# A change to a kernel

A Trainium2 kernel in raw Bass. Each change is traced through the code before it is run; then its result is given, and at the end why.

## The inputs

From the reference program:

~~~python
D_MODEL = 2048
BATCH = 1
SEQ = 512
DEPTH = 1
CTX_LEN = 256
GRID_W = 64
EPS = 1e-6
MIX_W = D_MODEL
HY_W = D_MODEL // 4
MLA_HEADS = 8
MLA_DN = 128
MLA_DR = 64
MLA_DV = 128
MLA_W = MLA_HEADS * MLA_DV
Q_RANK = D_MODEL // 4
KV_RANK = D_MODEL // 8
POOL_W = D_MODEL // 4
POOL_WINDOWS = (2, 4, 8, 16)
N_POOL_GROUPS = len(POOL_WINDOWS)
POOL_GROUP = POOL_W // N_POOL_GROUPS
SHORT_CONV = 3
FILTER_EMB = 33
FILTER_BANDS = (FILTER_EMB - 1) // 2
FILTER_HIDDEN = 64
DECAY_TARGET = 1e-2
FAST_DECAY = 0.3
SLOW_DECAY = 1.5
ROPE_BASE = 10000.0
Q_BLOCK = 128
ATTN_SCALE = (MLA_DN + MLA_DR) ** -0.5
OFF_HY = 0
OFF_HY_G = OFF_HY + 3 * HY_W
OFF_Q = OFF_HY_G + HY_W
OFF_KV = OFF_Q + Q_RANK
OFF_KR = OFF_KV + KV_RANK
OFF_MLA_G = OFF_KR + MLA_DR
OFF_POOL = OFF_MLA_G + MLA_W
OFF_POOL_G = OFF_POOL + POOL_W
N_IN = OFF_POOL_G + POOL_W
kernel_name = "hybrid_hyena_mla_pool_prefix_dit"
~~~

The reference program's inputs, by name, type and shape:

~~~text
x: float32 [1, 512, 2048]
c: float32 [1, 2048]
ctx: float32 [1, 256, 2048]
c_ctx: float32 [2048]
norm_g: float32 [1, 2048]
w_ada: float32 [1, 2048, 6144]
b_ada: float32 [1, 6144]
w_in: float32 [1, 2048, 4928]
hy_conv_w: float32 [1, 3, 1536]
hy_conv_b: float32 [1, 1536]
hf_w1: float32 [1, 33, 64]
hf_b1: float32 [1, 64]
hf_freq: float32 [1, 64]
hf_w2: float32 [1, 64, 64]
hf_b2: float32 [1, 64]
hf_w3: float32 [1, 64, 2048]
hy_bias: float32 [1, 2, 512]
q_norm_g: float32 [1, 512]
w_uq: float32 [1, 512, 1536]
kv_norm_g: float32 [1, 256]
w_ukv: float32 [1, 256, 2048]
w_pool: float32 [1, 4, 128, 128]
pool_scale: float32 [1, 512]
w_out: float32 [1, 2048, 2048]
final_norm_g: float32 [2048]
~~~

## The kernel

This version passes the check below. Parts that the changes do not touch are left out, as marked.

~~~python
import math
from contextlib import ExitStack
import numpy as np
import concourse.bass as bass
from concourse import mybir
F32 = mybir.dt.float32
F32R = mybir.dt.float32r
ALU = mybir.AluOpType
ACT = mybir.ActivationFunctionType
AX = mybir.AxisListType
P = 128
D = 2048
KT = D // P
L = 512
LC = 256
LK = L + LC
EPS = 1e-6
HEADS, DN, DR, DV = 8, 128, 64, 128
SCALE = (DN + DR) ** -0.5
HF = L // 2
P_BSH, P_BSC, P_BG, P_NG = 0, 16, 32, 48
P_CW, P_CB, P_HB, P_QG, P_KG, P_PS = 64, 100, 112, 120, 124, 126
N_PAR = 130
T_V, T_X1, T_X2, T_POOL, T_Q = 1, 5, 9, 13, 17
U_KV = 21 * L
U_COLS = U_KV + 3 * LK
A_TILES = 5
B_GROUPS = 17
CH = 4
KW = 4
# ... lines 31 to 33 left out
def project(nc, mem, t):
    par, U, UG, gcol = mem["par"], mem["U"], mem["UG"], mem["gcol"]
    with ExitStack() as ctx:
        def alloc(name, cols, dt=F32):
            return ctx.enter_context(nc.sbuf_tensor(name, [P, cols], dt))
        def sem(name):
            return ctx.enter_context(nc.semaphore(name))
# ... lines 41 to 56 stand in the diff
            return raw[:, bass.ts(k, LC)]
        def ada_ring(s):
            return U[:, 3 * L + s * 4096:3 * L + (s + 1) * 4096]
        def wa_raw(s):
# ... lines 61 to 68 stand in the diff
        ada_in = [sem(f"ada_in{s}") for s in range(2)]
# ... lines 70 to 185 stand in the diff
                if k >= 2:
                    eng.wait_ge(sum_done, k - 1)
# ... lines 188 to 306 stand in the diff
                if k == 0:
                    eng.tensor_copy(rstd[:], tmp[:, 0:LK]).then_inc(sum_done, 1)
# ... lines 309 to 384 stand in the diff
                for n, (w, x) in enumerate(((a, hh), (a, hl), (b, hh))):
                    mm = eng.matmul(ps[i][:], w, x, start=first and n == 0, stop=last and n == 2)
                if i >= 2:
                    o = ps[5 + (i - 2) // 2][:, (i % 2) * LC:(i % 2 + 1) * LC]
# ... lines 389 to 428 stand in the diff
                    for k in range(CH):
# ... lines 430 to 461 stand in the diff
    ident, ones = mem["ident"], mem["ones"]
    with ExitStack() as ctx:
        def alloc(name, cols, dt=F32):
            return ctx.enter_context(nc.sbuf_tensor(name, [P, cols], dt))
        def sem(name):
            return ctx.enter_context(nc.semaphore(name))
# ... lines 468 to 471 left out
        Z = alloc("z_spec", 8 * L)
# ... lines 473 to 477 left out
        ps = [ctx.enter_context(nc.psum_tensor(f"ph{i}", [P, 512], F32)) for i in range(8)]
# ... lines 479 to 497 left out
        silu_done, centre, conv_done = sem("gate_silu"), sem("centre_tap"), sem("conv_done")
# ... lines 499 to 507 left out
        block = ctx.enter_context(nc.Block())
        @block.sync
        def _(eng):
            eng.dma_start(hf[0:64, :], t["hf"]).then_inc(hf_in, 16)
            eng.dma_start(T[0:33, 0:L], t["feats"]).then_inc(feat_in, 16)
            eng.dma_start(K[:, 0:4096], t["tables"]).then_inc(tab_in, 16)
            for o in range(2):
                if o:
                    eng.wait_ge(g_lo_done, 4)
                    eng.wait_ge(g_lo_pool, 4)
                eng.dma_start(Z[:, 0:5 * L], t["decay"]).then_inc(dec_in, 16)
                eng.dma_start(Z[0:64, 5 * L:7 * L], t["w3"][o, :, :]).then_inc(dec_in, 16)
        @block.gpsimd
        def _(eng):
            steps = [0]
            def link(ins):
                steps[0] += 1
                ins.then_inc(pool_step, 1)
# ... lines 526 to 539 left out
            eng.tensor_tensor(fwd_lo[:], K[:, 0:2048], fwd_hi[:], ALU.subtract).then_inc(tab_lo, 1)
            eng.wait_ge(tab_hi, 2)
            eng.tensor_tensor(inv_lo[:], K[:, 2048:4096], inv_hi[:], ALU.subtract).then_inc(tab_lo, 1)
            for i in range(4, 10):
                conv(i)
            for o in range(2):
                for l in range(4 * o):
                    eng.wait_ge(taps_sq, 4 * o + l + 1)
                    sq = squares_of(l)
                    eng.tensor_tensor(sq[:, 0:L], sq[:, 0:L], sq[:, L:2 * L], ALU.add).then_inc(sq_sum, 1)
                for hf_ in range(2):
# ... lines 551 to 561 left out
                    eng.tensor_tensor(s, s, ta, ALU.add).then_inc(mirror_done, 1)
                    eng.wait_ge(mirror_done, n + 1)
                    for g in (2, 3):
                        eng.wait_ge(g_sum, 4 * n + g + 1)
                        eng.wait_ge(g_hi_done, 4 * n + g + 1)
                        src = (tmp(1), zz[3])[g - 2]
                        eng.tensor_tensor(halves(g_lo, 2 * g, hf_), as2(src), halves(g_hi, 2 * g, hf_), ALU.subtract).then_inc(g_lo_pool, 1)
        @block.scalar
        def _(eng):
            def turned(o, half):
                for b in range(2):
                    eng.wait_ge(tr_done, 2 * (2 * o + half) + b + 1)
                    dst = zt_hi[:, 2 * b * L:(2 * b + 2) * L].rearrange("p (t c) -> p t c", t=2)[:, :, half * 256:(half + 1) * 256]
                    eng.activation(dst, as2(ps[4 + 2 * half + b][:]), ACT.Copy).then_inc(zt_hi_done, 1)
            def centre_tap(i):
                eng.activation(u(i), u(i + 1), ACT.Identity, bias=par[:, P_CB + i:P_CB + i + 1],
                               scale=par[:, P_CW + 12 + i:P_CW + 13 + i]).then_inc(centre, 1)
# ... lines 579 to 591 left out
            for o in range(2):
# ... lines 593 to 616 left out
                for hf_ in range(2):
# ... lines 618 to 629 left out
                    for g in range(4):
                        eng.wait_ge(g_sum, 4 * n + g + 1)
                        src = (tmp(0), Z[:, (4 * hf_ + 2) * L:(4 * hf_ + 3) * L], tmp(1), Z[:, (4 * hf_ + 3) * L:(4 * hf_ + 4) * L])[g]
# ... lines 633 to 856 left out
def attend(nc, mem, t):
    par, U, UG, ident, ones, eps = (mem[n] for n in ("par", "U", "UG", "ident", "ones", "eps"))
    with ExitStack() as ctx:
        def alloc(name, cols, dt=F32):
            return ctx.enter_context(nc.sbuf_tensor(name, [P, cols], dt))
        def sem(name):
            return ctx.enter_context(nc.semaphore(name))
# ... lines 864 to 866 left out
        w_hi, w_lo = alloc("wh_hi", 2560, F32R), alloc("wh_lo", 2560, F32R)
# ... lines 868 to 873 left out
        psum = ctx.enter_context(nc.psum_tensor("pa", [P, 8, 512], F32))
        ps = [psum[:, i, :] for i in range(8)]
# ... lines 876 to 881 left out
        raw = U[:, T_Q * L:T_Q * L + 2560]
# ... lines 883 to 898 left out
        block = ctx.enter_context(nc.Block())
        SQ = [(q_t(i), L) for i in range(4)] + [(kv_t(i), LK) for i in range(2)]
        @block.sync
        def _(eng):
            for dst, n in ((rope_c, "rope_c"), (rope_s, "rope_s"), (swap[:], "swap"), (wp[:], "w_pool"), (edge[:], "edge")):
                eng.dma_start(dst, t[n]).then_inc(tab_in, 16)
            def load(p, early=False):
                if early:
                    eng.wait_ge(nrm_lo, 6)
                else:
                    eng.wait_ge(wh_lo, 2 * p)
                eng.dma_start(raw, t["w_heads"][bass.ds(p, 1), :, :].rearrange("a p n -> p (a n)")).then_inc(w_in, 16)
            load(0, True)
            with eng.Fori(1, 4) as p:
                load(p)
# ... lines 914 to 982 left out
                def cut(n):
                    eng.wait_ge(t_mm, 8 * p + n + 1)
                    if n == 4:
                        eng.wait_ge(pv_mm, 2 * p + 1)
                    o = (n % 4) * P
                    eng.activation(pt_hi[:].rearrange("p (k q) -> p k q", k=6)[:, :, o:o + P],
                                   psum[:, 4:6, :].rearrange("p a b -> p (a b)")[:, 0:LK].rearrange("p (k q) -> p k q", k=6),
                                   ACT.Copy).then_inc(pt_hi_done, 1)
# ... lines 991 to 1069 left out
                def cut(n):
                    eng.wait_ge(pt_hi_done, 8 * p + n + 1)
                    o = (n % 4) * P
                    lo, hi = (z[:].rearrange("p (k q) -> p k q", k=6)[:, :, o:o + P] for z in (pt_lo, pt_hi))
                    eng.tensor_tensor(lo, psum[:, 4:6, :].rearrange("p a b -> p (a b)")[:, 0:LK].rearrange("p (k q) -> p k q", k=6),
                                      hi, ALU.subtract).then_inc(pt_lo_done, 1)
# ... lines 1076 to 1201 left out
def emit(nc, mem, t, out):
    gcol, UG, ident, ones, eps = (mem[n] for n in ("gcol", "UG", "ident", "ones", "eps"))
    with ExitStack() as ctx:
        def alloc(name, cols, dt=F32):
            return ctx.enter_context(nc.sbuf_tensor(name, [P, cols], dt))
        def sem(name):
            return ctx.enter_context(nc.semaphore(name))
        m_hi, m_lo = alloc("m_hi", KT * L, F32R), alloc("m_lo", KT * L, F32R)
        raw = alloc("wo_raw", 2 * 2048)
        w_hi, w_lo = alloc("wo_hi", 2 * 2048, F32R), alloc("wo_lo", 2 * 2048, F32R)
        gate = alloc("gate_rows", D)
        gain = UG[:, 6144:8192]
        y = alloc("y", 4 * D)
        tmp = alloc("out_tmp", L)
        ss, rs = alloc("row_sums", 16), alloc("row_scale", 8)
        psum = ctx.enter_context(nc.psum_tensor("po", [P, 8, 512], F32))
        x_in, gain_in = sem("x_rows_in"), sem("gain_in")
        w_in = [sem(f"wo_in{s}") for s in range(2)]
        mix_hi, mix_lo, diag_done, gate_mm, gate_out = sem("mix_hi"), sem("mix_lo"), sem("diag_done"), sem("gate_rows_mm"), sem("gate_out")
        wo_hi, wo_lo, wo_mm, mm_done = sem("wo_hi_done"), sem("wo_lo_done"), sem("wo_mm"), sem("wo_bank_mm")
        scaled, y_done, sq_done, root_done, fin_done, stored = (sem("out_scaled"), sem("y_done_o"), sem("sq_done_o"), sem("root_done_o"),
                                                                sem("fin_done"), sem("stored"))
        row_sum, row_scale = sem("row_sum"), sem("row_scale_done")
        block = ctx.enter_context(nc.Block())
        @block.sync
        def _(eng):
            for n in range(16):
                s = n % 2
                if n >= 2:
                    eng.wait_ge(wo_lo, n - 1)
                eng.dma_start(raw[:, s * 2048:(s + 1) * 2048], t["w_out"][n, :, :]).then_inc(w_in[s], 16)
                if n == 1:
                    for i in range(4):
                        eng.dma_start(y[:, i * D:(i + 1) * D], t["x"][i * P:(i + 1) * P, :]).then_inc(x_in, 16)
                if n == 4:
                    eng.wait_ge(mix_lo, 16)
                    eng.dma_start(gain, t["gain"].to_broadcast([P, D])).then_inc(gain_in, 16)
            for i in range(4):
                eng.wait_ge(fin_done, i + 1)
                eng.dma_start(out[i * P:(i + 1) * P, :], y[:, i * D:(i + 1) * D]).then_inc(stored, 16)
            eng.wait_ge(stored, 64)
        @block.scalar
        def _(eng):
# ... lines 1245 to 1273 left out
            for tok in range(4):
                squares(3, tok)
                eng.wait_ge(row_sum, tok + 1)
                eng.activation(rs[:, 2 * tok:2 * tok + 1], rs[:, 2 * tok:2 * tok + 1], ACT.Sqrt, bias=eps[:, 0:1], scale=1.0 / D).then_inc(root_done, 1)
        @block.vector
        def _(eng):
            def mixed(i):
                eng.wait_ge(mix_hi, i + 1)
                eng.tensor_tensor(m_lo[:, i * L:(i + 1) * L], UG[:, i * L:(i + 1) * L], m_hi[:, i * L:(i + 1) * L], ALU.subtract).then_inc(mix_lo, 1)
            def low(n):
                s = n % 2
                eng.wait_ge(wo_hi, n + 1)
                eng.tensor_tensor(w_lo[:, s * 2048:(s + 1) * 2048], raw[:, s * 2048:(s + 1) * 2048],
                                  w_hi[:, s * 2048:(s + 1) * 2048], ALU.subtract).then_inc(wo_lo, 1)
            for i in range(16):
                if i >= 4:
                    eng.wait_ge(gate_mm, i - 3)
                eng.tensor_scalar(tmp[:, (i % 4) * P:(i % 4 + 1) * P], ident[:], gcol[:, i:i + 1], None, ALU.mult).then_inc(diag_done, 1)
# ... lines 1292 to 1299 left out
            eng.wait_ge(gate_mm, 16)
            eng.tensor_copy(gate[:].rearrange("p (a b) -> p a b", a=4), psum[:, 4:8, :]).then_inc(gate_out, 1)
            eng.wait_ge(gate_out, 1)
            eng.wait_ge(x_in, 64)
            def residual(b, tok):
# ... lines 1305 to 1308 left out
                eng.tensor_tensor(bank, bank, gate[:, b * L:(b + 1) * L], ALU.mult).then_inc(scaled, 1)
                eng.wait_ge(scaled, n + 1)
                eng.tensor_tensor(yy, bank, yy, ALU.add).then_inc(y_done, 1)
# ... lines 1312 to 1317 left out
            for tok in range(4):
# ... lines 1319 to 1321 left out
                eng.tensor_reduce(r[:, 0:1], ss[:, 4 * tok:4 * tok + 4], AX.X, ALU.add).then_inc(row_sum, 1)
# ... lines 1323 to 1328 left out
        def _(eng):
            for i in range(16):
                eng.wait_ge(diag_done, i + 1)
                eng.matmul(psum[:, 4 + i // 4, (i % 4) * P:(i % 4 + 1) * P], ones[:], tmp[:, (i % 4) * P:(i % 4 + 1) * P],
                           start=True, stop=True).then_inc(gate_mm, 1)
            for b in range(4):
# ... lines 1335 to 1338 left out
                for c in range(4):
# ... lines 1340 to 1342 left out
                    for tok in range(4):
                        for k in range(4):
                            kk = 4 * c + k
                            if b == 0 and tok == 0:
                                eng.wait_ge(mix_lo, kk + 1)
                            x, w = kk * L + tok * P, s * 2048 + k * L
                            for m, (a, v) in enumerate(((m_hi, w_hi), (m_hi, w_lo), (m_lo, w_hi))):
                                mm = eng.matmul(psum[:, 4 * (b % 2) + tok, :], a[:, x:x + P], v[:, w:w + L],
                                                start=(kk == 0 and m == 0), stop=(kk == 15 and m == 2))
                        if c == 3:
                            mm.then_inc(mm_done, 1)
                    if c < 3:
                        mm.then_inc(wo_mm, 1)
OUT, RET = [L, D], (1, L, D)
def build(nc, t, out):
    with ExitStack() as ctx:
        def alloc(name, cols):
            return ctx.enter_context(nc.sbuf_tensor(name, [P, cols], F32))
        mem = {n: alloc(n, c) for n, c in (("par", N_PAR), ("gcol", 16), ("ident", P), ("ones", P), ("eps", 1), ("UG", KT * L))}
        with nc.sbuf_tensor("U", [P, U_COLS], F32) as U:
# ... lines 1363 to 1367 left out
def layout(inputs):
    f = {n: np.asarray(a) for n, a in inputs.items()}
    def cols(a, n):
        return np.ascontiguousarray(a.reshape(n, P).T)
    w_ada, b_ada, w_in = f["w_ada"][0], f["b_ada"][0], f["w_in"][0]
    par = np.concatenate([
        cols(b_ada[:D], 16), cols(b_ada[D:2 * D], 16), cols(b_ada[2 * D:], 16), cols(f["norm_g"][0], 16),
        cols(f["hy_conv_w"][0], 36), cols(f["hy_conv_b"][0], 12), cols(f["hy_bias"][0], 8),
        cols(f["q_norm_g"][0], 4), cols(f["kv_norm_g"][0], 2), cols(f["pool_scale"][0], 4)], axis=1)
    o_hg, o_q, o_kv, o_kr, o_mg, o_pool, o_pg = 1536, 2048, 2560, 2816, 2880, 3904, 4416
    def tile(o):
        return w_in[:, o:o + P]
    k_rope = w_in[:, o_kr:o_kr + DR]
    first = [tile(0), tile(P), tile(o_kv), tile(o_kv + P), np.concatenate([k_rope, k_rope], axis=1)]
    rest = ([tile(i * P) for i in range(2, 12)] + [tile(o_pool + i * P) for i in range(4)]
            + [tile(o_q + i * P) for i in range(4)] + [tile(o_hg + i * P) for i in range(4)]
            + [tile(o_mg + i * P) for i in range(8)] + [tile(o_pg + i * P) for i in range(4)])
# ... lines 1385 to 1391 stand in the diff
                            + [m.T[i * P:(i + 1) * P] for m in waves for i in range(2)], axis=1)
    f32 = np.float32
    order = np.concatenate([np.arange(0, L, 2), np.arange(1, L, 2)])
    tt = np.linspace(0.0, 1.0, L, dtype=f32)[:, None]
    wpos = f32(2.0 * math.pi / L) * np.arange(L, dtype=f32)[:, None]
    bands = np.linspace(1e-4, 15, 16, dtype=f32)[None, :]
    feats = np.concatenate([tt, np.cos(bands * wpos), -np.sin(bands * wpos)], axis=1).astype(f32)[order]
    deltas = np.abs(np.linspace(math.log(1e-2) / 1.5, math.log(1e-2) / 0.3, L, dtype=f32))
    decay = np.exp(-tt * deltas).astype(f32)[order].reshape(4, P, L)
# ... lines 1401 to 1405 left out
    inv = (f32(10000.0) ** (-np.arange(16, dtype=f32) / f32(16))).astype(f32)
# ... lines 1407 to 1416 left out
        edge[g] = 2 * h / (np.minimum(at + h, L) - np.maximum(at - h, 0))
    uq = f["w_uq"][0].reshape(4, P, 4, 2, DN + DR)
    uq = np.concatenate([uq[..., 0, :DN], uq[..., 1, :DN], uq[..., 0, DN:], uq[..., 1, DN:]], axis=-1)
    ukv = f["w_ukv"][0].reshape(2, P, 4, 2, DN + DV)
    ukv = np.concatenate([ukv[..., 0, :DN], ukv[..., 1, :DN], ukv[..., 0, DN:], ukv[..., 1, DN:]], axis=-1)
# ... lines 1422 to 1428 stand in the diff
        "x": np.ascontiguousarray(f["x"][0]), "gain": f["final_norm_g"].reshape(1, D),
        "w_out": np.ascontiguousarray(f["w_out"][0].reshape(4, 4, P, 4, L).transpose(3, 0, 2, 1, 4)).reshape(16, P, 4 * L),
        "tables": tables.astype(f32),
        "feats": np.ascontiguousarray(feats.T),
        "decay": np.ascontiguousarray(np.concatenate([*decay, back], axis=1)),
        "hf": hf,
        "w3": np.ascontiguousarray(f["hf_w3"][0].reshape(64, 2, 1024).transpose(1, 0, 2)),
        "ident": np.eye(P, dtype=f32),
        "cond": np.stack([cols(f["c"], KT), cols(f["c_ctx"], KT)], axis=2).reshape(P, 2 * KT),
        "par": par,
# ... lines 1439 to 1445 stand in the diff
def kernel(**inputs):
    import concourse.bacc as _bacc
    from concourse.bass_utils import run_bass_kernel_spmd as _run
    arrays = layout(inputs)
    nc = _bacc.Bacc("TRN2", target_bir_lowering=False, num_devices=1)
    t = {n: nc.dram_tensor(f"in_{n}_dram", a.shape, mybir.dt.from_np(a.dtype), kind="ExternalInput").ap()
# ... lines 1452 to 1455 left out
    return r.results[0]["out_dram"].reshape(RET)
~~~

## The check

Each version is built for the chip and then run in the instruction-level simulator with its race detector on. The run must end, and the outputs must be finite and agree with the reference within bounds. A version can fail by a data race, a semaphore race, a deadlock, NaN or inf, wrong values, a read of memory that it has not written, or a refusal by the build. The simulator fills memory that was never written with NaN and refuses most reads of bytes that still belong to an earlier tile.

## Change 1, to the kernel above

~~~diff
--- before.py
+++ after.py
@@ -41,16 +41,21 @@
         h_hi, h_lo = alloc("h_hi", KT * L, F32R), alloc("h_lo", KT * L, F32R)
         raw = alloc("w_raw", KW * CH * 256)
         w_hi, w_lo = alloc("w_hi", 2 * CH * 256, F32R), alloc("w_lo", 2 * CH * 256, F32R)
-        wa_hi, wa_lo = alloc("wa_hi", 2 * A_TILES * P, F32R), alloc("wa_lo", 2 * A_TILES * P, F32R)
-        c_hi, c_lo = alloc("hc_hi", 2 * LC, F32R), alloc("hc_lo", 2 * LC, F32R)
-        tmp = alloc("h_tmp", 2 * LK)
-        rstd = alloc("rstd", LK)
-        cond, silu_c, parts = alloc("cond", 2 * KT), alloc("silu_c", 2 * KT), alloc("silu_parts", 4 * KT, F32R)
-        mod, mod1 = alloc("mod", 2 * 4), alloc("mod1", 2 * 2)
+        cond, silu_c, spread = alloc("cond", 2 * KT), alloc("silu_c", 2 * KT), alloc("silu_spread", 32 * KT)
+        mod, mod1 = alloc("mod", 4 * KT), alloc("mod1", 2 * KT)
         rows, comb = alloc("mod_rows", 256), alloc("comb", 2)
         ones, eps = mem["ones"], mem["eps"]
         ps = [ctx.enter_context(nc.psum_tensor(f"pp{i}", [P, 512], F32)) for i in range(8)]
         AW = A_TILES * P
+        early = ExitStack()
+        def alloc_early(name, cols, dt=F32):
+            return early.enter_context(nc.sbuf_tensor(name, [P, cols], dt))
+        wa_hi, wa_lo = alloc_early("wa_hi", 2 * AW, F32R), alloc_early("wa_lo", 2 * AW, F32R)
+        c_hi, c_lo = alloc_early("hc_hi", 2 * LC, F32R), alloc_early("hc_lo", 2 * LC, F32R)
+        tmp = alloc_early("h_tmp", 2 * LK)
+        rstd = alloc_early("rstd", LK)
+        early.close()
+        gate_raw = alloc("w_gate_raw", 4096)
         def x_tile(k):
             return UG[:, bass.ts(k, L)]
         def c_tile(k):
@@ -61,8 +66,6 @@
             return U[:, s * AW:(s + 1) * AW]
         def lane(x, s, n=1024, pitch=1024):
             return x[:, s * pitch:s * pitch + n]
-        gate_raw = tmp[:, 0:1024]
-        gate_hi, gate_lo = wa_hi[:, 0:1024], wa_lo[:, 0:1024]
         x_in = [sem(f"x_in{i}") for i in range(4)]
         c_in = [sem(f"c_in{i}") for i in range(2)]
         par_in, cond_in, const = sem("par_in"), sem("cond_in"), sem("const")
@@ -70,116 +73,83 @@
         wa_in = [sem(f"wa_in{s}") for s in range(2)]
         wb_in = [sem(f"wb_in{s}") for s in range(KW)]
         gate_in = sem("gate_in")
-        silu_done, parts_done = sem("silu_done"), sem("silu_parts_done")
+        silu_done, spread_done = sem("silu_done"), sem("silu_spread_done")
         sq_done, sum_done = sem("sq_done"), sem("sum_done")
         total_done, root_done, rstd_done = sem("total_done"), sem("root_done"), sem("rstd_done")
-        ada_hi_done, ada_lo_done, ada_mm = sem("ada_hi_done"), sem("ada_lo_done"), sem("ada_mm")
-        rows_done, comb_mm = sem("rows_done"), sem("comb_mm")
-        mod_done, scaled = sem("mod_done"), sem("scaled")
+        ada_mm, rows_done, comb_mm = sem("ada_mm"), sem("rows_done"), sem("comb_mm")
+        mod_done, mod_step, mod_scale, scaled = sem("mod_done"), sem("mod_step"), sem("mod_scale"), sem("scaled")
         h_hi_done, h_lo_done = sem("h_hi_done"), sem("h_lo_done")
         wa_hi_done, wa_lo_done = sem("wa_hi_done"), sem("wa_lo_done")
         mmA_done, evA_done = sem("mmA_done"), sem("evA_done")
         wb_hi_done, wb_lo_done = sem("wb_hi_done"), sem("wb_lo_done")
         ev_done, mmc_done = sem("ev_done"), sem("mmc_done")
-        gate_hi_done, gate_lo_done, gate_mm = sem("gate_hi_done"), sem("gate_lo_done"), sem("gate_mm")
-        gate_rows, gate_comb, gate_done = sem("gate_rows_out"), sem("gate_comb"), sem("gate_done")
-        dve_step = sem("dve_step_p")
-        def bodies(eng, body):
-            body(0, 0)
-            with eng.Fori(0, 6) as i:
-                body(2 * i + 1, 1)
-                body(2 * i + 2, 0)
-            body(13, 1)
-            body(14, 0)
-            body(15, 1)
-        def has(j, ahead):
-            return not isinstance(j, int) or j + ahead < KT
+        gate_mm, gate_rows, gate_comb, gate_done = sem("gate_mm"), sem("gate_rows_out"), sem("gate_comb"), sem("gate_done")
         block = ctx.enter_context(nc.Block())
         @block.sync
         def _(eng):
             eng.dma_start(cond[:], t["cond"]).then_inc(cond_in, 16)
-            def load(j, s, early=False):
-                if not early:
-                    eng.wait_ge(ada_lo_done, 4 * j - 4)
-                eng.dma_start(ada_ring(s), t["w_ada"][bass.ds(j, 1), :, :].rearrange("a p n -> p (a n)")).then_inc(ada_in[s], 16)
-                if not early:
-                    eng.wait_ge(wa_lo_done, j - 1)
-                eng.dma_start(wa_raw(s), t["wa"][bass.ds(j, 1), :, :].rearrange("a p n -> p (a n)")).then_inc(wa_in[s], 16)
-            load(0, 0, True)
-            eng.dma_start(par[:], t["par"]).then_inc(par_in, 16)
-            eng.dma_start(mem["ident"][:], t["ident"]).then_inc(par_in, 16)
-            eng.dma_start(comb[0:4, :], t["comb"]).then_inc(par_in, 16)
-            load(1, 1, True)
-            with eng.Fori(1, KT // 2) as i:
-                load(2 * i, 0)
-                load(2 * i + 1, 1)
-            def load_b(n, s, first=False):
-                if first:
-                    eng.wait_ge(h_lo_done, KT)
-                else:
-                    eng.wait_ge(wb_lo_done, n - KW + 1)
-                eng.dma_start(raw[:, s * 1024:(s + 1) * 1024],
-                              t["wb"][bass.ds(n, 1), :, :].rearrange("a p n -> p (a n)")).then_inc(wb_in[s], 16)
-            def load_gate(m, first=False):
-                if not first:
-                    eng.wait_ge(gate_lo_done, m)
-                eng.dma_start(gate_raw, t["w_gate"][bass.ds(m, 1), :, :].rearrange("a p n -> p (a n)")).then_inc(gate_in, 16)
-            for s in range(KW):
-                load_b(s, s, True)
-            load_gate(0, True)
-            with eng.Fori(1, 9) as i:
-                for s in range(KW):
-                    load_b(KW * i + s, s)
-            for s in range(KW):
-                load_b(36 + s, s)
-                load_gate(s + 1)
-            with eng.Fori(1, 7) as i:
-                for s in range(KW):
-                    load_b(36 + KW * i + s, s)
-                    load_gate(KW * i + s + 1)
-            for s in range(KW):
-                load_b(64 + s, s)
-                if s < 3:
-                    load_gate(29 + s)
-        @block.gpsimd
-        def _(eng):
-            def cut(j, s):
-                eng.wait_ge(wa_hi_done, j + 1)
-                eng.tensor_tensor(lane(wa_lo, s, AW, AW), wa_raw(s), lane(wa_hi, s, AW, AW), ALU.subtract).then_inc(wa_lo_done, 1)
-            with eng.Fori(0, KT // 2) as i:
-                cut(2 * i, 0)
-                cut(2 * i + 1, 1)
-        @block.scalar
-        def _(eng):
             for i in range(4):
                 eng.dma_start(UG[:, i * 2048:(i + 1) * 2048], t["xT"][:, i * 2048:(i + 1) * 2048]).then_inc(x_in[i], 16)
                 if i % 2:
                     h = i // 2
                     eng.dma_start(raw[:, h * 2048:(h + 1) * 2048], t["cT"][:, h * 2048:(h + 1) * 2048]).then_inc(c_in[h], 16)
-            def piece(j, i, s, early=False):
-                n = 4 * j + i
-                eng.wait_ge(ada_in[s], 8 * (j - s) + 16)
-                if not early:
-                    eng.wait_ge(ada_mm, n - 1)
-                eng.activation(lane(w_hi, i % 2), ada_ring(s)[:, i * 1024:(i + 1) * 1024], ACT.Copy).then_inc(ada_hi_done, 1)
-            def tokens(j, s, early=False):
-                if not early:
+            for j in range(KT):
+                if j >= 2:
+                    eng.wait_ge(ada_mm, j - 1)
+                eng.dma_start(ada_ring(j % 2), t["w_ada"][j, :, :]).then_inc(ada_in[j % 2], 16)
+                if j >= 2:
+                    eng.wait_ge(wa_lo_done, j - 1)
+                eng.dma_start(wa_raw(j % 2), t["wa"][j, :, :]).then_inc(wa_in[j % 2], 16)
+            def load_b(n):
+                s = n % KW
+                if n < KW:
+                    eng.wait_ge(h_lo_done, 4 * n + 4)
+                else:
+                    eng.wait_ge(wb_lo_done, n - KW + 1)
+                eng.dma_start(raw[:, s * 1024:(s + 1) * 1024], t["wb"][n, :, :]).then_inc(wb_in[s], 16)
+            def load_gate(q):
+                if q:
+                    eng.wait_ge(gate_mm, q)
+                else:
+                    eng.wait_ge(mmA_done, KT)
+                eng.dma_start(gate_raw[:], t["w_gate"][q, :, :]).then_inc(gate_in, 16)
+            for n in range(4 * B_GROUPS):
+                load_b(n)
+                if n >= 28 and n % 4 == 0 and n // 4 - 7 < 8:
+                    load_gate(n // 4 - 7)
+        @block.gpsimd
+        def _(eng):
+            for j in range(KT):
+                s = j % 2
+                eng.wait_ge(wa_hi_done, j + 1)
+                if j >= 2:
+                    eng.wait_ge(mmA_done, j - 1)
+                eng.tensor_tensor(lane(wa_lo, s, AW, AW), wa_raw(s), lane(wa_hi, s, AW, AW), ALU.subtract).then_inc(wa_lo_done, 1)
+        @block.scalar
+        def _(eng):
+            eng.dma_start(par[:], t["par"]).then_inc(par_in, 16)
+            eng.dma_start(mem["ident"][:], t["ident"]).then_inc(par_in, 16)
+            eng.dma_start(comb[:], t["comb"]).then_inc(par_in, 16)
+            def tokens(j):
+                s = j % 2
+                if j >= 2:
                     eng.wait_ge(mmA_done, j - 1)
                 eng.wait_ge(scaled, j + 1)
                 eng.activation(h_hi[:, bass.ts(j, L)], tmp[:, s * LK:s * LK + L], ACT.Identity,
-                               bias=mod[:, 4 * s:4 * s + 1], scale=1.0)
+                               bias=mod[:, 4 * j:4 * j + 1], scale=1.0)
                 eng.activation(lane(c_hi, s, LC, LC), tmp[:, s * LK + L:(s + 1) * LK], ACT.Identity,
-                               bias=mod[:, 4 * s + 1:4 * s + 2], scale=1.0).then_inc(h_hi_done, 1)
-            def rows_of_w(j, s):
-                eng.wait_ge(wa_in[s], 8 * (j - s) + 16)
-                eng.activation(lane(wa_hi, s, AW, AW), wa_raw(s), ACT.Copy).then_inc(wa_hi_done, 1)
+                               bias=mod[:, 4 * j + 1:4 * j + 2], scale=1.0).then_inc(h_hi_done, 1)
+            def rows_of_w(j):
+                eng.wait_ge(wa_in[j % 2], 16 * (j // 2) + 16)
+                if j >= 2:
+                    eng.wait_ge(mmA_done, j - 1)
+                eng.activation(lane(wa_hi, j % 2, AW, AW), wa_raw(j % 2), ACT.Copy).then_inc(wa_hi_done, 1)
             eng.wait_ge(cond_in, 16)
             eng.activation(silu_c[:], cond[:], ACT.Silu).then_inc(silu_done, 1)
             eng.wait_ge(silu_done, 1)
-            eng.activation(parts[:].rearrange("p (k r) -> p k r", r=4)[:, :, 0:2],
-                           silu_c[:].rearrange("p (k r) -> p k r", r=2), ACT.Copy).then_inc(parts_done, 1)
-            for i in range(4):
-                piece(0, i, 0, i < 2)
+            eng.wait_ge(const, 3)
+            eng.activation(spread[:].rearrange("p (k r) -> p k r", r=32)[:, :, 0:2],
+                           silu_c[:].rearrange("p (k r) -> p k r", r=2), ACT.Copy).then_inc(spread_done, 1)
             for k in range(KT):
                 eng.wait_ge(x_in[k // 4], 16)
                 eng.wait_ge(c_in[k // 8], 16)
@@ -188,119 +158,77 @@
                 s = k % 2
                 eng.activation(tmp[:, s * LK:s * LK + L], x_tile(k), ACT.Square)
                 eng.activation(tmp[:, s * LK + L:(s + 1) * LK], c_tile(k), ACT.Square).then_inc(sq_done, 1)
-            piece(1, 0, 1)
-            piece(1, 1, 1)
-            rows_of_w(0, 0)
             eng.wait_ge(total_done, 1)
-            eng.wait_ge(const, 2)
             eng.wait_ge(sum_done, KT)
             eng.activation(tmp[:, 0:L], ps[5][:], ACT.Sqrt, bias=eps[:, 0:1], scale=1.0 / D)
             eng.activation(tmp[:, L:LK], ps[6][:, 0:LC], ACT.Sqrt, bias=eps[:, 0:1], scale=1.0 / D).then_inc(root_done, 1)
-            piece(1, 2, 1)
-            piece(1, 3, 1)
-            piece(2, 0, 0)
-            tokens(0, 0, True)
-            def body(j, s):
-                if has(j, 2):
-                    piece(j + 2, 1, s)
-                    piece(j + 2, 2, s)
-                if has(j, 1):
-                    tokens(j + 1, 1 - s, isinstance(j, int) and j == 0)
-                if has(j, 2):
-                    piece(j + 2, 3, s)
-                if has(j, 1):
-                    rows_of_w(j + 1, 1 - s)
-                if has(j, 3):
-                    piece(j + 3, 0, 1 - s)
-            bodies(eng, body)
-            eng.wait_ge(mmA_done, KT)
-            eng.activation(U[:, L:2 * L], ps[0][:], ACT.Copy)
-            eng.activation(U[:, 2 * L:3 * L], ps[1][:], ACT.Copy).then_inc(evA_done, 1)
+            rows_of_w(0)
+            rows_of_w(1)
+            for j in range(KT):
+                tokens(j)
+                if 1 <= j < KT - 1:
+                    rows_of_w(j + 1)
+            def high_b(n):
+                eng.wait_ge(wb_in[n % KW], 16 * (n // KW) + 16)
+                if n >= 2:
+                    eng.wait_ge(mmc_done, n - 1)
+                eng.activation(lane(w_hi, n % 2), raw[:, (n % KW) * 1024:(n % KW + 1) * 1024], ACT.Copy).then_inc(wb_hi_done, 1)
             def context(i):
                 eng.activation(U[:, U_KV + i * LK:U_KV + i * LK + L], ps[2 + i][:], ACT.Copy)
                 eng.activation(U[:, U_KV + i * LK + L:U_KV + (i + 1) * LK],
                                ps[5 + i // 2][:, (i % 2) * LC:(i % 2 + 1) * LC], ACT.Copy).then_inc(evA_done, 1)
-            def high_b(n, s, r, early=False):
-                eng.wait_ge(wb_in[r], 4 * (n - r) + 16)
-                if not early:
-                    eng.wait_ge(mmc_done, n - 1)
-                eng.activation(lane(w_hi, s), raw[:, r * 1024:(r + 1) * 1024], ACT.Copy).then_inc(wb_hi_done, 1)
-            def high_gate(m, early=False):
-                eng.wait_ge(gate_in, 16 * m + 16)
-                if not early:
-                    eng.wait_ge(gate_mm, m)
-                eng.activation(gate_hi, gate_raw, ACT.Copy).then_inc(gate_hi_done, 1)
-            def evacuate(g, pset, dst):
+            def evacuate(g):
                 eng.wait_ge(mmc_done, 4 * g + 4)
                 for i in range(2):
-                    ins = eng.activation(dst(i), ps[2 * pset + i][:], ACT.Copy)
+                    dst = U[:, bass.ts(3 + 2 * g + i, L)] if g < 9 else UG[:, bass.ts(2 * (g - 9) + i, L)]
+                    ins = eng.activation(dst, ps[2 * (g % 2) + i][:], ACT.Copy)
                 ins.then_inc(ev_done, 1)
-            def to_u(g):
-                return lambda i: U[:, bass.ts(3 + 2 * g + i, L)]
-            def to_gate(g):
-                return lambda i: UG[:, bass.ts(2 * (g - 9) + i, L)]
-            def group(g, gp, prev, q=None, early=False):
-                for c in range(CH):
-                    high_b(4 * g + c, c % 2, c, early and c < 2)
-                    if q is not None:
-                        high_gate(4 * q + c, isinstance(q, int) and q == 0 and c == 0)
-                    if c == 1 and prev is not None:
-                        evacuate(g - 1, 1 - gp, prev)
-                    if early and c < 3:
-                        context(c)
-            group(0, 0, None, early=True)
-            with eng.Fori(0, 4) as i:
-                group(2 * i + 1, 1, to_u(2 * i))
-                group(2 * i + 2, 0, to_u(2 * i + 1))
-            group(9, 1, to_u(8), 0)
-            group(10, 0, to_gate(9), 1)
-            with eng.Fori(1, 4) as i:
-                group(2 * i + 9, 1, to_gate(2 * i + 8), 2 * i)
-                group(2 * i + 10, 0, to_gate(2 * i + 9), 2 * i + 1)
-            evacuate(16, 0, to_gate(16))
+            high_b(0)
+            high_b(1)
+            eng.wait_ge(mmA_done, KT)
+            eng.activation(U[:, L:2 * L], ps[0][:], ACT.Copy)
+            eng.activation(U[:, 2 * L:3 * L], ps[1][:], ACT.Copy).then_inc(evA_done, 1)
+            for i in range(3):
+                context(i)
+            for n in range(2, 4 * B_GROUPS):
+                high_b(n)
+                if n % 4 == 1:
+                    evacuate(n // 4 - 1)
+            evacuate(B_GROUPS - 1)
         @block.vector
         def _(eng):
             eng.memset(ones[:], 1.0).then_inc(const, 1)
             eng.memset(eps[:], EPS).then_inc(const, 1)
-            def piece(j, i, s):
-                eng.wait_ge(ada_hi_done, 4 * j + i + 1)
-                eng.tensor_tensor(lane(w_lo, i % 2), ada_ring(s)[:, i * 1024:(i + 1) * 1024], lane(w_hi, i % 2),
-                                  ALU.subtract).then_inc(ada_lo_done, 1)
+            eng.memset(spread[:], 0.0).then_inc(const, 1)
             def rows_out(j):
-                eng.wait_ge(ada_mm, 4 * j + 4)
-                eng.tensor_copy(rows[0:4, :], ps[7][0:4, 0:256]).then_inc(rows_done, 1)
-            def modulation(j, s):
-                m, m1 = mod[:, 4 * s:4 * s + 4], mod1[:, 2 * s:2 * s + 2]
+                eng.wait_ge(ada_mm, j + 1)
+                eng.tensor_copy(rows[:], ps[7][:, 0:256]).then_inc(rows_done, 1)
+            def modulation(j):
+                m, m1 = mod[:, 4 * j:4 * j + 4], mod1[:, 2 * j:2 * j + 2]
                 eng.wait_ge(comb_mm, j + 1)
-                eng.tensor_scalar(m1, ps[7][:, 258:260], par[:, bass.ds(P_BSC + j, 1)], 1.0, ALU.add, ALU.add).then_inc(dve_step, 1)
-                eng.tensor_scalar(m[:, 0:2], ps[7][:, 256:258], par[:, bass.ds(P_BSH + j, 1)], None, ALU.add).then_inc(mod_done, 1)
-                eng.wait_ge(dve_step, 2 * j + 1)
-                eng.tensor_scalar(m[:, 2:4], m1, par[:, bass.ds(P_NG + j, 1)], None, ALU.mult).then_inc(dve_step, 1)
-            def scale(j, s):
-                m = mod[:, 4 * s:4 * s + 4]
-                eng.wait_ge(dve_step, 2 * j + 2)
-                eng.wait_ge(mod_done, j + 1)
+                eng.tensor_scalar(m1, ps[7][:, 258:260], par[:, P_BSC + j:P_BSC + j + 1], 1.0, ALU.add, ALU.add).then_inc(mod_step, 1)
+                eng.tensor_scalar(m[:, 0:2], ps[7][:, 256:258], par[:, P_BSH + j:P_BSH + j + 1], None, ALU.add).then_inc(mod_done, 1)
+                eng.wait_ge(mod_step, j + 1)
+                eng.tensor_scalar(m[:, 2:4], m1, par[:, P_NG + j:P_NG + j + 1], None, ALU.mult).then_inc(mod_scale, 1)
+            def scale(j):
+                s = j % 2
+                m = mod[:, 4 * j:4 * j + 4]
+                eng.wait_ge(mod_scale, j + 1)
                 eng.scalar_tensor_tensor(out=tmp[:, s * LK:s * LK + L], in0=x_tile(j), scalar=m[:, 2:3],
                                          in1=rstd[:, 0:L], op0=ALU.mult, op1=ALU.mult)
                 eng.scalar_tensor_tensor(out=tmp[:, s * LK + L:(s + 1) * LK], in0=c_tile(j), scalar=m[:, 3:4],
                                          in1=rstd[:, L:LK], op0=ALU.mult, op1=ALU.mult).then_inc(scaled, 1)
-            def tokens(j, s):
-                m = mod[:, 4 * s:4 * s + 4]
+            def tokens(j):
+                s = j % 2
+                m = mod[:, 4 * j:4 * j + 4]
                 eng.wait_ge(scaled, j + 1)
+                eng.wait_ge(mod_done, j + 1)
                 eng.wait_ge(h_hi_done, j + 1)
                 eng.scalar_tensor_tensor(out=h_lo[:, bass.ts(j, L)], in0=tmp[:, s * LK:s * LK + L], scalar=m[:, 0:1],
                                          in1=h_hi[:, bass.ts(j, L)], op0=ALU.add, op1=ALU.subtract)
                 eng.scalar_tensor_tensor(out=lane(c_lo, s, LC, LC), in0=tmp[:, s * LK + L:(s + 1) * LK],
                                          scalar=m[:, 1:2], in1=lane(c_hi, s, LC, LC),
                                          op0=ALU.add, op1=ALU.subtract).then_inc(h_lo_done, 1)
-            eng.wait_ge(parts_done, 1)
-            pv = parts[:].rearrange("p (k r) -> p k r", r=4)
-            eng.tensor_tensor(pv[:, :, 2:4], silu_c[:].rearrange("p (k r) -> p k r", r=2), pv[:, :, 0:2],
-                              ALU.subtract).then_inc(parts_done, 1)
-            for i in range(4):
-                piece(0, i, 0)
-            rows_out(0)
-            eng.wait_ge(par_in, 48)
             for k in range(KT):
                 eng.wait_ge(sq_done, k + 1)
                 s = k % 2
@@ -309,76 +237,66 @@
                 else:
                     eng.wait_ge(sum_done, k)
                     eng.tensor_tensor(rstd[:], rstd[:], tmp[:, s * LK:(s + 1) * LK], ALU.add).then_inc(sum_done, 1)
-            modulation(0, 0)
-            piece(1, 0, 1)
-            piece(1, 1, 1)
+            eng.wait_ge(par_in, 48)
+            rows_out(0)
+            modulation(0)
+            rows_out(1)
+            modulation(1)
             eng.wait_ge(root_done, 1)
             eng.reciprocal(rstd[:], tmp[:, 0:LK]).then_inc(rstd_done, 1)
             eng.wait_ge(rstd_done, 1)
-            scale(0, 0)
-            piece(1, 2, 1)
-            piece(1, 3, 1)
-            rows_out(1)
-            piece(2, 0, 0)
-            tokens(0, 0)
-            def body(j, s):
-                if has(j, 1):
-                    modulation(j + 1, 1 - s)
-                if has(j, 2):
-                    piece(j + 2, 1, s)
-                if has(j, 1):
-                    scale(j + 1, 1 - s)
-                if has(j, 2):
-                    piece(j + 2, 2, s)
-                if has(j, 1):
-                    tokens(j + 1, 1 - s)
-                if has(j, 2):
-                    piece(j + 2, 3, s)
-                    rows_out(j + 2)
-                if has(j, 3):
-                    piece(j + 3, 0, 1 - s)
-            bodies(eng, body)
-            def low_b(n, s, r):
+            scale(0)
+            rows_out(2)
+            tokens(0)
+            for j in range(KT):
+                if j + 1 < KT:
+                    scale(j + 1)
+                if j + 2 < KT:
+                    modulation(j + 2)
+                if j + 1 < KT:
+                    tokens(j + 1)
+                if j + 3 < KT:
+                    rows_out(j + 3)
+            def low_b(n):
                 eng.wait_ge(wb_hi_done, n + 1)
-                eng.tensor_tensor(lane(w_lo, s), raw[:, r * 1024:(r + 1) * 1024], lane(w_hi, s), ALU.subtract).then_inc(wb_lo_done, 1)
-            with eng.Fori(0, 9) as i:
-                for s in range(4):
-                    low_b(4 * i + s, s % 2, s)
-            def columns(q):
+                eng.tensor_tensor(lane(w_lo, n % 2), raw[:, (n % KW) * 1024:(n % KW + 1) * 1024], lane(w_hi, n % 2),
+                                  ALU.subtract).then_inc(wb_lo_done, 1)
+            def gate_copy(q):
+                eng.wait_ge(gate_mm, q + 1)
+                eng.tensor_copy(rows[:], ps[7][:, 0:256]).then_inc(gate_rows, 1)
+            def gate_column(q):
                 eng.wait_ge(gate_comb, q + 1)
-                eng.tensor_tensor(gcol[:, bass.ds(2 * q, 2)], ps[7][:, 256:260:2], par[:, bass.ds(P_BG + 2 * q, 2)],
+                eng.tensor_tensor(gcol[:, 2 * q:2 * q + 2], ps[7][:, 256:260:2], par[:, P_BG + 2 * q:P_BG + 2 * q + 2],
                                   ALU.add).then_inc(gate_done, 1)
-            def gates(q, first=False):
-                for c in range(4):
-                    low_b(36 + 4 * q + c, c % 2, c)
-                    if c == 0 and not first:
-                        columns(q - 1)
-                    eng.wait_ge(gate_hi_done, 4 * q + c + 1)
-                    eng.tensor_tensor(gate_lo, gate_raw, gate_hi, ALU.subtract).then_inc(gate_lo_done, 1)
-                eng.wait_ge(gate_mm, 4 * q + 4)
-                eng.tensor_copy(rows[0:4, :], ps[7][0:4, 0:256]).then_inc(gate_rows, 1)
-            gates(0, True)
-            with eng.Fori(1, 8) as q:
-                gates(q)
-            columns(7)
+            for n in range(4 * B_GROUPS):
+                low_b(n)
+                q = n // 4 - 9
+                if n >= 36 and n % 4 == 2:
+                    gate_copy(q)
+                if n >= 36 and n % 4 == 0 and q >= 1:
+                    gate_column(q - 1)
+            gate_column(7)
         @block.tensor
         def _(eng):
-            def piece(j, i, whole=None):
-                if i == 0 and whole is None:
+            def vectors(src, done):
+                for kk in range(KT):
+                    strip = kk % 4
+                    mm = eng.matmul(ps[7][32 * strip:32 * strip + 32, 0:256], spread[:, 32 * kk:32 * kk + 32],
+                                    src[:, kk * 256:(kk + 1) * 256], start=kk < 4, stop=kk >= KT - 4,
+                                    tile_position=(0, 32 * strip))
+                mm.then_inc(done, 1)
+            def ada(j):
+                if j:
                     eng.wait_ge(mod_done, j)
-                    eng.wait_ge(dve_step, 2 * j - 1)
-                eng.wait_ge(ada_lo_done, 4 * j + i + 1)
-                for k in range(4):
-                    kk = 4 * i + k
-                    for n, w in enumerate((w_hi, w_lo)):
-                        mm = eng.matmul(ps[7][0:4, 0:256], parts[:, 4 * kk:4 * kk + 4], lane(w, i % 2)[:, k * 256:(k + 1) * 256],
-                                        start=(kk == 0 and n == 0), stop=(kk == KT - 1 and n == 1))
-                mm.then_inc(ada_mm, 1)
+                    eng.wait_ge(mod_step, j)
+                eng.wait_ge(ada_in[j % 2], 16 * (j // 2) + 16)
+                vectors(ada_ring(j % 2), ada_mm)
             def combine(done, n, signal):
                 eng.wait_ge(done, n)
-                eng.matmul(ps[7][:, 256:258], rows[0:4, 0:P], comb[0:4, :], start=True, stop=True)
-                eng.matmul(ps[7][:, 258:260], rows[0:4, P:2 * P], comb[0:4, :], start=True, stop=True).then_inc(signal, 1)
-            def tile(i, j, s, first, last):
+                eng.matmul(ps[7][:, 256:258], rows[:, 0:P], comb[:], start=True, stop=True)
+                eng.matmul(ps[7][:, 258:260], rows[:, P:2 * P], comb[:], start=True, stop=True).then_inc(signal, 1)
+            def tile(i, j):
+                first, last, s = j == 0, j == KT - 1, j % 2
                 hh, hl = h_hi[:, bass.ts(j, L)], h_lo[:, bass.ts(j, L)]
                 ch, cl = lane(c_hi, s, LC, LC), lane(c_lo, s, LC, LC)
                 a, b = (lane(w, s, AW, AW)[:, i * P:(i + 1) * P] for w in (wa_hi, wa_lo))
@@ -389,40 +307,37 @@
                     for n, (w, x) in enumerate(((a, ch), (a, cl), (b, ch))):
                         mm = eng.matmul(o, w, x, start=first and n == 0 and i != 3, stop=last and n == 2, skip_group_check=True)
                 return mm
-            eng.wait_ge(parts_done, 2)
-            for i in range(4):
-                piece(0, i, True)
+            eng.wait_ge(spread_done, 1)
+            ada(0)
             eng.wait_ge(par_in, 48)
-            combine(rows_done, 1, comb_mm)
             eng.wait_ge(const, 1)
             eng.wait_ge(sum_done, KT)
             eng.matmul(ps[5][:], ones[:], rstd[:, 0:L], start=True, stop=True)
             eng.matmul(ps[6][:, 0:LC], ones[:], rstd[:, L:LK], start=True, stop=True).then_inc(total_done, 1)
-            for i in range(4):
-                piece(1, i)
+            combine(rows_done, 1, comb_mm)
+            ada(1)
             combine(rows_done, 2, comb_mm)
+            ada(2)
             eng.wait_ge(root_done, 1)
-            def body(j, s):
-                first, last = isinstance(j, int) and j == 0, isinstance(j, int) and j == KT - 1
+            for j in range(KT):
+                if j + 2 < KT:
+                    combine(rows_done, j + 3, comb_mm)
                 eng.wait_ge(wa_lo_done, j + 1)
                 eng.wait_ge(h_lo_done, j + 1)
                 for i in range(A_TILES):
-                    mm = tile(i, j, s, first, last)
-                    if i < 4 and has(j, 2):
-                        piece(j + 2, i)
+                    mm = tile(i, j)
                 mm.then_inc(mmA_done, 1)
-                if has(j, 2):
-                    combine(rows_done, j + 3, comb_mm)
-            bodies(eng, body)
-            def group(g, pset, early=False, q=None):
-                if q is not None and not (isinstance(q, int) and q == 0):
-                    combine(gate_rows, q, gate_comb)
+                if j + 3 < KT:
+                    ada(j + 3)
+            for g in range(B_GROUPS):
+                pset = g % 2
+                if g >= 10:
+                    combine(gate_rows, g - 9, gate_comb)
                 for c in range(CH):
                     n = 4 * g + c
-                    s = c % 2
                     if c == 0:
-                        if early:
-                            eng.wait_ge(evA_done, 1 if pset == 0 else 3)
+                        if g < 2:
+                            eng.wait_ge(evA_done, 1 if g == 0 else 3)
                         else:
                             eng.wait_ge(ev_done, g - 1)
                     eng.wait_ge(wb_lo_done, n + 1)
@@ -430,32 +345,17 @@
                         kk = c * CH + k
                         hh, hl = h_hi[:, kk * L:(kk + 1) * L], h_lo[:, kk * L:(kk + 1) * L]
                         for i in range(2):
-                            o = s * 1024 + k * 256 + i * P
+                            o = (c % 2) * 1024 + k * 256 + i * P
                             for m, (w, x) in enumerate(((w_hi, hh), (w_hi, hl), (w_lo, hh))):
                                 mm = eng.matmul(ps[2 * pset + i][:], w[:, o:o + P], x,
                                                 start=(kk == 0 and m == 0), stop=(kk == KT - 1 and m == 2))
-                        if k == 1 and q is not None:
-                            if c == 0 and not (isinstance(q, int) and q == 0):
-                                eng.wait_ge(gate_done, q)
-                            eng.wait_ge(gate_lo_done, 4 * q + c + 1)
-                            for kg in range(4):
-                                kp = 4 * c + kg
-                                for m, w in enumerate((gate_hi, gate_lo)):
-                                    gm = eng.matmul(ps[7][0:4, 0:256], parts[:, 4 * kp:4 * kp + 4], w[:, kg * 256:(kg + 1) * 256],
-                                                    start=(kp == 0 and m == 0), stop=(kp == KT - 1 and m == 1))
-                            gm.then_inc(gate_mm, 1)
                     mm.then_inc(mmc_done, 1)
-            group(0, 0, True)
-            group(1, 1, True)
-            group(2, 0)
-            with eng.Fori(1, 4) as i:
-                group(2 * i + 1, 1)
-                group(2 * i + 2, 0)
-            group(9, 1, q=0)
-            with eng.Fori(1, 4) as i:
-                group(2 * i + 8, 0, q=2 * i - 1)
-                group(2 * i + 9, 1, q=2 * i)
-            group(16, 0, q=7)
+                    if g >= 9 and c == 1:
+                        q = g - 9
+                        if q:
+                            eng.wait_ge(gate_done, q)
+                        eng.wait_ge(gate_in, 16 * q + 16)
+                        vectors(gate_raw[:], gate_mm)
             combine(gate_rows, 8, gate_comb)
 def hyena(nc, mem, t):
     par, U, UG = mem["par"], mem["U"], mem["UG"]
@@ -1385,7 +1285,7 @@
     wa = np.concatenate(first, axis=1).reshape(KT, P, A_TILES * P)
     wb = np.concatenate(rest, axis=1).reshape(CH, CH, P, B_GROUPS, 256).transpose(3, 0, 2, 1, 4)
     ss = np.stack([w_ada[:, :D].reshape(KT, P, KT, P), w_ada[:, D:2 * D].reshape(KT, P, KT, P)], axis=3)
-    gate = w_ada[:, 2 * D:].reshape(4, 4, P, 8, 256).transpose(3, 0, 2, 1, 4)
+    gate = w_ada[:, 2 * D:].reshape(KT, P, 8, 256).transpose(2, 1, 0, 3)
     w = np.pi * (2 * np.arange(HF) + 1) / (2.0 * L)
     waves = [fn(np.outer(2 * np.arange(HF) + odd, w)) for fn in (np.cos, np.sin) for odd in (0, 1)]
     tables = np.concatenate([m[i * P:(i + 1) * P] for m in waves for i in range(2)]
@@ -1422,7 +1322,7 @@
     w_heads = np.concatenate([uq.transpose(2, 1, 0, 3).reshape(4, P, 1536), ukv.transpose(2, 1, 0, 3).reshape(4, P, 1024)], axis=2)
     return {
         "rope_c": np.cos(ang).astype(f32), "rope_s": np.sin(ang).astype(f32), "swap": swap,
-        "comb": np.array([[1, 0], [0, 1], [1, 0], [0, 1]], f32),
+        "comb": np.tile(np.eye(32, 2, dtype=f32), (4, 1)),
         "edge": np.tile(edge.reshape(1, 64), (P, 1)),
         "w_pool": np.ascontiguousarray(f["w_pool"][0].transpose(1, 0, 2)).reshape(P, 4 * P),
         "w_heads": np.ascontiguousarray(w_heads),
@@ -1439,7 +1339,7 @@
         "xT": np.ascontiguousarray(f["x"][0].T.reshape(KT, P, L).transpose(1, 0, 2)).reshape(P, KT * L),
         "cT": np.ascontiguousarray(f["ctx"][0].T.reshape(KT, P, LC).transpose(1, 0, 2)).reshape(P, KT * LC),
         "w_ada": np.ascontiguousarray(ss.transpose(2, 1, 0, 3, 4)).reshape(KT, P, 4096),
-        "w_gate": np.ascontiguousarray(gate).reshape(32, P, 1024),
+        "w_gate": np.ascontiguousarray(gate).reshape(8, P, 4096),
         "wa": np.ascontiguousarray(wa),
         "wb": np.ascontiguousarray(wb).reshape(4 * B_GROUPS, P, CH * 256),
     }
~~~

### Trace

1. The diff, hunk by hunk.
 - Allocations: `parts` becomes `spread` (512 columns) and `mod`/`mod1` grow to 64/32. `wa_*`, `c_*`, `tmp` and `rstd` move to a stack that closes before `gate_raw` (4096 columns).
 - Helpers and semaphores: `gate_hi`/`gate_lo`, `ada_hi_done`/`ada_lo_done` and `dve_step` go. `mod_step`, `mod_scale` and `spread_done` arrive.
 - Sync: unrolled loads of x, `w_ada`, `wa`, `wb` and eight gate loads.
 - GpSimd: unrolled cut.
 - Scalar: weight pieces removed, evacuation unrolled.
 - Vector: low parts of ada and gate removed, gate copies kept.
 - Tensor: fp32 matmuls into four 32-row strips of `ps[7]`, and `vectors(gate_raw[:], gate_mm)` in groups 9 to 16.
 - Layout: `comb` is [128, 2], `w_gate` is [8, 128, 4096].

2. Space. Outer tensors: 130+16+128+128+1+8192 = 8595 columns, and U is 10752+2304 = 13056.
 Project, without the early stack: 16384+4096+4096+32+32+512+64+32+256+2 = 25506.
 Early stack: 1280+1280+512+512+1536+768 = 5888; `gate_raw` (4096) reuses that room.
 The sum is 53045 columns, 212180 bytes, against about 212,800. That leaves about 600 bytes; small padding of `eps`, `comb` and `par` fits. It is tight, but it fits on the printed figures.

3. Does `gate_raw` overwrite live early data? It covers `wa_*`, `c_*` and the first 512 columns of `tmp`. `load_gate(0)` has `eng.wait_ge(mmA_done, KT)`. The sixteenth `mmA_done` follows the tensor waits `wa_lo_done` 16 and `h_lo_done` 16, and the latter follows `h_hi_done` 16. All readers are finished.

4. Strips. For kk = 0..3, `start=kk < 4` opens strips 0..3, and kk = 12..15 closes them. Outputs are partitions 32s to 32s+31 of bank 7. The Trainium skill's PSUM page says `first_mm` clears per bank and written quadrant, so the four groups are independent. Its column tile matches the output's start partition. `spread` columns 2..31 are zero from the memset; the scalar copy waits `const` 3. `comb` picks rows 0 and 1 of each strip, so the sum is complete and every row of `rows` is written.

5. Bank 7 handshake. `ada(j)` waits `mod_done` j and `mod_step` j, both PSUM reads of `modulation(j-1)`. That modulation waited `comb_mm` j, which waited `rows_done` j. For j=3: `rows_out(2)`, `combine(2)`, `modulation(2)` and then `ada(3)` are ordered. `rows` is rewritten only after the preceding modulation saw its combine. No overlap appears.

6. Progress of phase A. Tensor trip 0: `combine(2)` needs `rows_done` 3, from `rows_out(2)` ahead of `tokens(0)`. That copy needs `ada_mm` 3; `ada(2)` needs the j=2 load, which waits only `ada_mm` 1.
 Trip 7: `combine(9)` needs `rows_out(9)`, in vector trip 6, fed by `ada(9)` in tensor trip 6, which needs `modulation(8)`, also vector trip 6 and ahead of it.
 Last: trip 13 runs `combine(15)`, trips 14 and 15 run tiles only. Sync at j=15 waits `ada_mm` 14 and `wa_lo_done` 14, both reachable. Phase A advances.

7. `scale(j)` lost its wait on `mod_done`. `mod_scale` belongs to a later instruction of the same strict-FIFO vector queue, and the bias columns are never reused. `tokens` on vector waits `mod_done` directly. Scalar reads the bias after `scaled`, which comes behind that write on the vector queue. Closed.

8. Raw slots. `load_b(n)` for n<4 waits `h_lo_done` 4n+4: slot n holds context tiles 4n..4n+3, each read by `scale` before then. Later loads wait `wb_lo_done` n-3, the low part of chunk n-4. Closed.

9. Can the single sync queue stall between `wb` and gate loads? The lines are `if n >= 28 and n % 4 == 0 and n // 4 - 7 < 8:` and `load_gate(n // 4 - 7)`.
 At n=28, q=0: waits `mmA_done` 16, satisfied.
 At n=32, after `load_b(32)`, q=1: `eng.wait_ge(gate_mm, q)` asks for `gate_mm` 1. Loads 33 and later stand behind this wait.

10. Who raises `gate_mm` to 1? Only `vectors(gate_raw[:], gate_mm)` under `if g >= 9 and c == 1`, first at g=9, c=1, n=4*9+1=37. Before it the tensor queue executes `eng.wait_ge(wb_lo_done, n + 1)`, that is 38.
 `low_b(37)` needs `wb_hi_done` 38. `high_b(37)` needs `wb_in[1]` at 16*9+16 = 160, the increment of `load_b(37)`.
 In fact chunk 33 already starves: `wb_in[1]` must reach 16*8+16 = 144, but loads 1, 5, ..., 29 give only 128.

11. Could another queue issue chunk 33? The scalar queue's DMAs are only `par`, `ident` and `comb`. All `wb` loads are in the sync loop, and `gate_mm` has no other increment. The cycle is sync (`gate_mm` 1), tensor (chunk 37), vector, scalar, `load_b(33)` and back to sync. Timing cannot break it.

12. Weighing. Steps 2 to 8 close, with the margin of about 600 bytes the main residual risk of a build refusal. The cycle of steps 9 to 11 is certain on every schedule and occurs before any output is stored. The forecast is that execution stops with sync waiting for `gate_mm` 1 after `load_b(32)`.

Verdict before the run: it deadlocks (chance of passing: 3 in 100).

### Result

The version deadlocked.

~~~text
DeadlockException: Deadlock detected!
simulate(): machine quiescent with 52 timeline(s) still parked — deadlock:
  core 0 I-1144: parked on SemWait { wait: SyncWait { sync_type: semaphore, id: 138, ant_name: Some("wb_hi_done"), wait_mode: sem_ge_imm, wait_value: Some(34), wait_reg: None }, receive_overhead_ns: 7 }
  core 0 I-188: parked on SemWait { wait: SyncWait { sync_type: semaphore, id: 142, ant_name: Some("gate_mm"), wait_mode: sem_ge_imm, wait_value: Some(1), wait_reg: None }, receive_overhead_ns: 0 }
  core 0 I-2855: parked on SemWait { wait: SyncWait { sync_type: semaphore, id: 139, ant_name: Some("wb_lo_done"), wait_mode: sem_ge_imm, wait_value: Some(34), wait_reg: None }, receive_overhead_ns: 29 }
[cut]
~~~

## Trying a fix

Steps 9 to 11 found it: `gate_mm` 1 is `load_gate(1)` on sync; `wb_hi_done` 34 and `wb_lo_done` 34 are chunk 33 on vector and tensor. The message is cut. A repair must issue gate load q after chunk 33+4q and no later than chunk 42+4q.

~~~diff
--- before.py
+++ after.py
@@ -116,6 +116,6 @@
             for n in range(4 * B_GROUPS):
                 load_b(n)
-                if n >= 28 and n % 4 == 0 and n // 4 - 7 < 8:
-                    load_gate(n // 4 - 7)
+                if n >= 36 and n % 4 == 0:
+                    load_gate(n // 4 - 9)
         @block.gpsimd
         def _(eng):
~~~

`load_gate(q)` now follows `load_b(36+4q)`. Its wait for `gate_mm` q needs only chunk 33+4q, already issued, and `vectors` of gate q needs no chunk past 37+4q beforehand. The eight loads fall at n=36 to 64, so q runs 0 to 7. Space and counts are unchanged. What remains is a fault in the gate handshake or the later phases that the deadlock hid; the waits on `gate_rows`, `gate_comb` and `gate_done` form no cycle. Chance of passing: 90 in 100.

The patched version passed the check.

The run confirms that the deadlock is gone; the patched version was not run on a chip. The patch cures the fault and keeps the rest of the change. It places each gate load eight chunks later than the change did; of the eight, only gate load 0 could have stayed where it was. The cause's lower bound "after chunk 33+4q" is required only for q of 1 or more: `load_gate(0)` waits for `mmA_done`, not `gate_mm`, and may come earlier.

## Why change 1 failed

The deciding rule comes from the code: a load cannot stand behind a wait that is released only after that load's data has been used. Here `load_b(33)` stands behind the wait for `gate_mm` 1, which is raised only after the tensor queue has used chunks 33 to 37. Before the change the wait was `eng.wait_ge(gate_lo_done, m)`, with quarter loads placed so that `load_gate(s + 1)` followed `load_b(36 + s)`, the chunk its count needed.

A chip would hang too: the Trainium skill's DMA page says semaphore waits are made on the issuing sequencer before dispatch. Not run there.

The trace in hindsight. The forecast was right. Steps 9 to 11 decided it, and they hold.

Step 2's margin of about 600 bytes left a build refusal open; the failing version was simulated, so that doubt is settled. The patched version keeps the allocations, the bank 7 strips and the dropped `mod_done` wait of steps 2 to 7 unchanged and passes the check, which supports those closings in the simulator. No second fault showed.

To carry over. When two load streams with their own back-pressure waits share one in-order queue, check for each wait which loads the raising of its semaphore depends on, through every queue on the way, and that all of these loads are issued before the wait.
